# A change to a kernel

A Trainium2 kernel in Tile. Each change is traced through the code before it is run; then its result is given, and at the end why.

## The inputs

From the reference program:

~~~python
D_MODEL = 2048
BATCH = 1
SEQ = 256
DEPTH = 2
N_EVEN = (DEPTH + 1) // 2
N_ODD = DEPTH // 2
N_MEM = 256
ROPE_THETA = 500000.0
ROT_FRAC = 4
EPS = 1e-6
Q_BLOCK = 128
MLA_HEADS = 8
MLA_Q_RANK = 512
MLA_KV_RANK = 256
MLA_NOPE = 128
MLA_ROPE = 64
MLA_V = 128
MOBA_HEADS = 8
MOBA_DH = 128
MOBA_BLOCK = 256
MOBA_TOPK = 3
MOBA_QCHUNK = 32
SWA_HEADS = 16
SWA_KV_HEADS = 2
SWA_DH = 64
SWA_WINDOW = 128
DIL_HEADS = 6
DIL_DH = 128
DIL_PATTERNS = ((128, 1), (512, 4), (2048, 16))
MEM_HEADS = 4
MEM_DH = 128
MEMQ_W = MEM_HEADS * MEM_DH
EVEN_VW = MLA_HEADS * MLA_V + MOBA_HEADS * MOBA_DH + MEMQ_W
EVEN_SPLITS = (MLA_Q_RANK, MLA_KV_RANK, MLA_ROPE, 3 * MOBA_HEADS * MOBA_DH, MEMQ_W, EVEN_VW)
EVEN_IN = sum(EVEN_SPLITS)
ODD_VW = SWA_HEADS * SWA_DH + DIL_HEADS * DIL_DH + MEMQ_W
ODD_SPLITS = ((SWA_HEADS + 2 * SWA_KV_HEADS) * SWA_DH, 3 * DIL_HEADS * DIL_DH, MEMQ_W, ODD_VW)
ODD_IN = sum(ODD_SPLITS)
kernel_name = "hybrid_mla_moba_swa_dilated_memory"
def setup_inputs(seed: int = 0) -> dict:
    key = jax.random.key(seed)
    ks = jax.random.split(key, 20)
    def dense(k, shape):
        return jax.random.normal(k, shape, jnp.float32) * shape[-2] ** -0.5
    def gain(k, shape):
        return 1.0 + 0.02 * jax.random.normal(k, shape, jnp.float32)
    return {
        "x": jax.random.normal(ks[0], (BATCH, SEQ, D_MODEL), jnp.float32),
        "mem": jax.random.normal(ks[1], (BATCH, N_MEM, D_MODEL), jnp.float32),
        "ev_norm_g": gain(ks[2], (N_EVEN, D_MODEL)),
        "ev_w_in": dense(ks[3], (N_EVEN, D_MODEL, EVEN_IN)),
        "ev_q_norm_g": gain(ks[4], (N_EVEN, MLA_Q_RANK)),
        "ev_w_uq": dense(ks[5], (N_EVEN, MLA_Q_RANK, MLA_HEADS * (MLA_NOPE + MLA_ROPE))),
        "ev_kv_norm_g": gain(ks[6], (N_EVEN, MLA_KV_RANK)),
        "ev_w_ukv": dense(ks[7], (N_EVEN, MLA_KV_RANK, MLA_HEADS * (MLA_NOPE + MLA_V))),
        "ev_mem_norm_g": gain(ks[8], (N_EVEN, D_MODEL)),
        "ev_w_mem_kv": dense(ks[9], (N_EVEN, D_MODEL, 2 * MEMQ_W)),
        "ev_w_out": dense(ks[10], (N_EVEN, EVEN_VW, D_MODEL)),
        "od_norm_g": gain(ks[11], (N_ODD, D_MODEL)),
        "od_w_in": dense(ks[12], (N_ODD, D_MODEL, ODD_IN)),
        "od_sinks": 0.5 * jax.random.normal(ks[13], (N_ODD, SWA_HEADS), jnp.float32),
        "od_mem_norm_g": gain(ks[14], (N_ODD, D_MODEL)),
        "od_w_mem_kv": dense(ks[15], (N_ODD, D_MODEL, 2 * MEMQ_W)),
        "od_w_out": dense(ks[16], (N_ODD, ODD_VW, D_MODEL)),
        "final_norm_g": gain(ks[17], (D_MODEL,)),
    }
def setup_inputs(seed=0):
    import zlib
    import numpy as np
    out = dict(_drawn_inputs(seed))
    spreads = {}
    factors = {'ev_norm_g': 8.0,
     'ev_q_norm_g': 8.0,
     'ev_kv_norm_g': 8.0,
     'ev_mem_norm_g': 8.0,
     'od_norm_g': 8.0,
     'od_sinks': 180.256,
     'od_mem_norm_g': 8.0,
     'final_norm_g': 22.65}
    for name, (base, spread) in spreads.items():
        noise = np.random.default_rng([zlib.crc32(name.encode()), seed]).standard_normal(out[name].shape)
        drawn = base * np.exp(spread * noise) if base else spread * noise
        out[name] = __import__('jax').numpy.asarray(drawn.astype(out[name].dtype))
    for name, factor in factors.items():
        out[name] = (out[name] * factor).astype(out[name].dtype)
    return out
~~~

## The kernel

This version passes the check below. Parts that the changes do not touch are left out, as marked.

~~~python
from collections import deque
from contextlib import ExitStack
import numpy as np
import concourse.bass as bass
import concourse.tile as tile
from concourse import mybir
from concourse._compat import with_exitstack
F32 = mybir.dt.float32
F32R = mybir.dt.float32r
AF = mybir.ActivationFunctionType
OP = mybir.AluOpType
PSUM = bass.MemoryType.PSUM
DRAM = bass.MemoryType.DRAM
S = 256
D = 2048
EPS = 1e-6
NEG = -1e30
HB = 4
RB = 4
AHEAD = HB - 1
NQK = 11
NBIG = 4
NSPL = 4
XIN, XSQ, MSQ = 9, 16, 24
LEAD = 32
WCOLS, BCOL = 1088, 24
def _cols(start, n=128):
    return np.arange(start, start + n)
class Grp:
    def __init__(self, kind, parts, order=None):
        self.kind, self.parts = kind, parts
        if kind == "b":
            if order is None:
                (_, cols, kt, _), = parts
                order = [(0, m, k) for m in range(len(cols)) for k in range(kt)]
            self.order = order
            assert len(order) % 8 == 0
            self.sizes = [1024] * (len(order) // 8)
        else:
            self.mat, self.cols, self.kt, self.rows = parts[0]
            self.nc = len(self.cols)
            self.sizes = [2 * self.nc] * (self.kt // 2)
    def pack(self, mats):
        if self.kind == "a":
            w = mats[self.mat] if self.rows is None else mats[self.mat][self.rows]
            w = w[:, self.cols].reshape(self.kt // 2, 2, 128, self.nc)
            return w.transpose(0, 2, 1, 3).reshape(-1)
        out = np.empty((len(self.order), 128, 128), np.float32)
        for i, (mat, cols, kt, rows) in enumerate(self.parts):
            w = mats[mat] if rows is None else mats[mat][rows]
            w = w[:, np.concatenate(cols)].reshape(kt, 128, len(cols), 128)
            at = [j for j, t in enumerate(self.order) if t[0] == i]
            out[at] = w[[self.order[j][2] for j in at], :, [self.order[j][1] for j in at], :]
        return out.reshape(-1, 8, 128, 128).transpose(0, 2, 1, 3).reshape(-1)
# ... lines 55 to 57 left out
def _gate0(kt):
    return _cols(4416 + kt * 128)
def _rows1():
    r = []
    for k in KORD1:
        if k < 8:
            r.append(np.concatenate([_cols(k * 64, 64), _cols((k + 8) * 64, 64)]))
        else:
            r.append(_cols(k * 128))
    return np.concatenate(r)
def _gate1(kt):
    if kt < 8:
        return 4096 + np.concatenate([_cols(kt * 64, 64), _cols((kt + 8) * 64, 64)])
    return 4096 + _cols(kt * 128)
def _plan():
    p = []
    def add(name, kind, mat, cols, kt, rows=None, order=None):
        p.append((name, Grp(kind, [(mat, cols, kt, rows)], order)))
# ... lines 76 to 135 left out
NLAY = 1280
G_EV, G_EVM, G_OD, G_ODM, G_Q, G_KV = 0, 16, 32, 48, 64, 68
def _consts():
    f = np.float32
    def tab(rot):
        inv = (f(1.0) / (f(500000.0) ** (np.arange(0, rot, 2, dtype=f) / f(rot)))).astype(f)
        ang = (np.arange(S, dtype=f)[:, None] * inv[None, :]).astype(f)
        return np.cos(ang).T.astype(f), np.sin(ang).T.astype(f)
# ... lines 144 to 159 left out
    dist = qi - ki
    def blocks(m):
        return np.concatenate([m[0:128, 0:128], m[128:256, 0:256]], axis=1)
    l0[:, 512:896] = blocks(np.where(dist >= 0, f(0), f(NEG)))
    l1 = c[:, C_LAY + NLAY:]
    c16, s16 = tab(16)
    l1[:, 0:256] = 1.0
    for p in range(128):
        r = p % 64
        if r < 16:
            l1[p, 0:256] = c16[r % 8]
            l1[p, 256:512] = -s16[r % 8] if r < 8 else s16[r % 8]
    l1[:, 512:896] = blocks(np.where((dist >= 0) & (dist <= 127), f(0), f(NEG)))
    cnt = ((dist >= 0) & (dist <= 128)).astype(f) + ((dist >= 0) & (dist % 4 == 0)) \
        + ((dist >= 0) & (dist % 16 == 0))
    ln = np.log(np.maximum(cnt, 1.0).astype(np.float64)) * np.sqrt(128.0)
    l1[:, 896:1280] = blocks(np.where(cnt > 0, ln, NEG).astype(f))
    return c
@with_exitstack
def body(ctx, tc, xr, xT, memT, memr, wall, gains, fing, sinks, consts, out):
    nc = tc.nc
    plan = _plan()
    pers = ctx.enter_context(tc.tile_pool(name="pers", bufs=1))
    wp = ctx.enter_context(tc.tile_pool(name="wp", bufs=1))
    work = ctx.enter_context(tc.tile_pool(name="work", bufs=1))
    small = ctx.enter_context(tc.tile_pool(name="small", bufs=1))
    ps = ctx.enter_context(tc.tile_pool(name="ps", bufs=1, space=PSUM))
    dram = ctx.enter_context(tc.tile_pool(name="dram", bufs=1, space=DRAM))
    ctx.enter_context(tc.manual_schedule())
    class Free:
        def __init__(self, name, n, shape, pool=None, dt=F32):
            self.name = name
            self.free = deque((pool or pers).tile(shape, dt, name=f"{name}{i}") for i in range(n))
            self.low = n
        def get(self):
            assert self.free, f"no {self.name} left"
            t = self.free.popleft()
            self.low = min(self.low, len(self.free))
            return t
        def put(self, t):
            self.free.append(t)
    pers.tile([128, LEAD], F32, name="lead")
    bufA = pers.tile([128, 18, 512], F32R, name="bufA")
    bufB = pers.tile([128, 20, 512], F32R, name="bufB")
    cst = small.tile([128, C_LAY], F32, name="cst")
    lay = small.tile([128, NLAY], F32, name="lay")
    gn = small.tile([128, 70], F32, name="gn")
    snk = small.tile([128, 2, 16], F32, name="snk")
    ones = small.tile([128, 128], F32, name="ones")
    warm = small.tile([128, 2], F32, name="warm")
    mhalf = small.tile([128, 2], F32, name="mhalf")
    Rm = small.tile([128, 256], F32, name="Rm")
    rm = small.tile([128, 2], F32, name="rm")
    kpe = [None, bufA[:, 16, :], bufA[:, 17, :]]
    kc = [None, bufB[:, 16, :]]
    vz = small.tile([128, 2, 128], F32, name="vz")
    vzr = bufB[:, 19, :].rearrange("p (a s c) -> p a s c", a=2, s=2)
    qk = Free("qk", NQK, [128, 256])
    big = Free("big", NBIG, [128, 1024])
    vr = Free("vr", 2, [128, 1024], dt=F32R)
    spl = Free("spl", NSPL, [128, 512], dt=F32R)
    osg = qk
    banks = Free("at", 4, [128, 512], ps)
    ident = cst[:, C_ID:C_ID + 128]
    x1d = dram.tile([4, 128, 1024], F32, name="x1d")
    def wtile(tag, n=256, bufs=2):
        return (small if n < 256 else work).tile([128, n], F32, name=tag, tag=tag, bufs=bufs)
    sizes, offs, kinds = [], [], []
    first = {}
    o = 0
    for name, g in plan:
        first[name] = len(sizes)
        for s in g.sizes:
            sizes.append(s)
            kinds.append(g.kind)
            offs.append(o)
            o += 128 * s
    npieces = len(sizes)
    inserts = {}
    for j in range(4):
# ... lines 240 to 254 left out
    for i in range(npieces):
        stream += inserts.get(i, [])
        if i not in early:
            stream.append(("w", i))
    X, XB = {}, {}
    st8 = {"dma": 0, "use": 0, "inflight": 0}
    raws, splits = {}, {}
    def issue(it):
        if it[0] in "we":
            i = it[1]
            n = sizes[i]
            t = wp.tile([128, 1024], F32, name="raw", tag="raw", bufs=RB)
            src = bass.AP(tensor=wall.tensor, offset=wall.offset + offs[i], ap=[[n, 128], [1, n]])
            nc.sync.dma_start(t[:, :n], src)
            raws[it] = t
        elif it[0] in "mq":
            t = wp.tile([128, 1024], F32, name="raw", tag="raw", bufs=RB)
# ... lines 272 to 274 left out
        elif it[0] == "g":
            for h in range(4):
                t = qk.get()
                GF.append(t)
                nc.sync.dma_start(t, bass.AP(tensor=fing.tensor, offset=fing.offset + 256 * (4 * it[1] + h),
                                             ap=[[0, 128], [1, 256]]))
        elif it[0] == "c":
            nc.sync.dma_start(cst, consts[:, 0:C_LAY])
            nc.sync.dma_start(lay, consts[:, C_LAY:C_LAY + NLAY])
            nc.sync.dma_start(snk[:, 0, :], bass.AP(tensor=sinks.tensor, offset=sinks.offset, ap=[[0, 128], [1, 16]]))
        else:
            t = big.get()
            nc.sync.dma_start(t, (None, xr, x1d)[it[1]][it[2]])
            X[it[1], it[2]] = t.rearrange("p (t c) -> p t c", t=2)
            XB[it[1], it[2]] = t
    def dma_ahead():
        while st8["dma"] < len(stream):
            if st8["dma"] == 1:
                nc.sync.dma_start(gn, gains)
            it = stream[st8["dma"]]
            if it[0] in "wemq":
                if st8["inflight"] == RB:
                    return
                st8["inflight"] += 1
            issue(it)
            st8["dma"] += 1
    later = []
    def consume(it, late=False):
        if it[0] in "we":
# ... lines 304 to 309 left out
            else:
                c = BCOL if kinds[i] == "b" else 0
                hi, lo = (wp.tile([128, WCOLS], F32R, name=h, tag=h, bufs=HB)[:, c:c + 1024] for h in ("hi", "lo"))
            nc.scalar.activation(hi[:, :n], raw[:, :n], AF.Copy)
            splits[i] = (hi, lo)
            def sub():
                nc.vector.tensor_tensor(lo[:, :n], raw[:, :n], hi[:, :n].bitcast(F32), op=OP.subtract)
                st8["inflight"] -= 1
                dma_ahead()
# ... lines 319 to 322 left out
        elif it[0] == "m":
# ... lines 324 to 326 left out
            for k in range(4):
                kt = 4 * j + k
                m = raw[:, 256 * k:256 * (k + 1)]
                g = gn[:, gc + kt:gc + kt + 1]
                nc.scalar.activation(dst[:, kt, 0:256], m, AF.Copy, scale=g)
                nc.vector.scalar_tensor_tensor(dst[:, kt, 256:512], m, g, dst[:, kt, 0:256].bitcast(F32),
                                               op0=OP.mult, op1=OP.subtract)
# ... lines 334 to 341 left out
    GF, nsq = [], [0, 0]
    def ensure(n, late=False):
        n = min(n, npieces)
        while n not in splits and st8["use"] < len(stream) and (n < npieces):
            it = stream[st8["use"]]
            consume(it, late and it == ("w", n))
            st8["use"] += 1
            dma_ahead()
    def sumsq(acc, src, first):
        if first:
            nc.scalar.activation(acc, src, AF.Square)
        else:
            n = src.shape[-1]
            t = wtile("sq", 512, 1)
            nc.scalar.activation(t[:, 0:n], src, AF.Square)
            nc.vector.tensor_tensor(acc, acc, t[:, 0:n], op=OP.add)
    active, queue = [], deque()
    ctl = {"i": 0, "gap": 0, "pace": 5, "max": 4, "heads": 0}
    def launch(g):
        active.append(g)
    def head(g):
        ctl["heads"] += 1
        yield from g
        ctl["heads"] -= 1
    def run_bg():
        ctl["gap"] += 1
        if queue and ctl["heads"] < ctl["max"] and ctl["gap"] >= ctl["pace"]:
            active.append(head(queue.popleft()))
            ctl["gap"] = 0
        for g in list(active):
            try:
                next(g)
            except StopIteration:
                active.remove(g)
    mmring = deque()
    def mmtile():
        if len(mmring) == 4:
            mmring.popleft()["force"]()
        mmring.append({})
        return ps.tile([128, 512], F32, name="mm", tag="mm", bufs=4), mmring[-1]
    def g_evac(slots, evac):
        it = evac()
        left = [1]
        def force():
            if left:
                left.clear()
                for _ in it:
                    pass
        for r in slots:
            r["force"] = force
        yield
        while left:
            try:
                next(it)
# ... lines 396 to 399 left out
    def step(halves):
        i = ctl["i"]
        ensure(i)
        done = []
        halves(*splits[i], 0, done)
        while later:
            later.pop(0)()
        for g in done:
# ... lines 408 to 411 left out
        del splits[i]
        ensure(i + AHEAD, True)
        for g in done:
            launch(g)
        run_bg()
        ctl["i"] = i + 1
    pos = {"g": 0}
    def run(name, xv, evac):
# ... lines 420 to 423 left out
        if g.kind == "b":
# ... lines 425 to 427 left out
            def piece(chunk):
                def mm(hi, lo, half, done):
                    for s, (u, m, kt) in list(enumerate(chunk))[4 * half:4 * half + 4]:
# ... lines 431 to 435 left out
                        c = slice(128 * s, 128 * s + 128)
                        nc.tensor.matmul(p, hi[:, c], x, start=kt == 0, stop=False, skip_group_check=True)
                        nc.tensor.matmul(p[:, 0:256], lo[:, c], x[:, 0:256], start=False,
                                         stop=last, skip_group_check=True)
# ... lines 440 to 444 left out
        else:
            n = g.nc
            def piece(k0):
                def mm(hi, lo, half, done):
# ... lines 449 to 454 left out
                    for t in range(2):
                        p = cur[t][0][:, 0:n]
                        xh = x[:, 128 * t:128 * t + 128]
                        xl = x[:, 256 + 128 * t:256 + 128 * t + 128]
                        nc.tensor.matmul(p, xh, hi[:, w], start=kt == 0, stop=False, skip_group_check=True)
                        nc.tensor.matmul(p, xh, lo[:, w], start=False, stop=False, skip_group_check=True)
                        nc.tensor.matmul(p, xl, hi[:, w], start=False, stop=kt == g.kt - 1,
                                         skip_group_check=True)
                    if kt == g.kt - 1:
                        done.append(g_evac([cur[0][1], cur[1][1]], lambda: evac(0, [cur[0][0], cur[1][0]])))
# ... lines 465 to 467 left out
    def fold(p, o, R=None):
        t = wtile("tmp", bufs=2)
        nc.scalar.activation(t, p[:, 256:512], AF.Copy)
        yield
        nc.vector.tensor_tensor(o, p[:, 0:256], t, op=OP.add)
        if R is not None:
            nc.vector.tensor_tensor(o, o, R, op=OP.mult)
    def split(src, dst):
        hi, lo = (dst[:, 0], dst[:, 1]) if len(dst.shape) == 3 else (dst[:, 0:256], dst[:, 256:512])
        nc.scalar.activation(hi, src, AF.Copy)
        yield
        nc.vector.tensor_tensor(lo, src, hi.bitcast(F32), op=OP.subtract)
    SH16 = [(i + 16) % 32 for i in range(32)]
    SH8 = [i ^ 8 if i < 16 else i for i in range(32)]
    def rope(t, cs, sn, n, mask):
        sw = wtile("rope", bufs=1)
        nc.vector.stream_shuffle(sw[0:n], t[0:n], mask)
        nc.gpsimd.tensor_tensor(t[0:n], t[0:n], cs[0:n], op=OP.mult)
        nc.gpsimd.tensor_tensor(sw[0:n], sw[0:n], sn[0:n], op=OP.mult)
        def add():
            yield
            nc.vector.tensor_tensor(t[0:n], t[0:n], sw[0:n], op=OP.add)
        launch(add())
    def rope32(t):
        rope(t, cst[:, C_R32C:C_R32C + 256], cst[:, C_R32S:C_R32S + 256], 32, SH16)
    def rope_l(t, mask):
        rope(t, lay[:, 0:256], lay[:, 256:512], 128, mask)
    def rsqrt(s, n, r, w=2):
        nc.vector.tensor_scalar(s[:, 0:w], s[:, 0:w], 1.0 / n, EPS, op0=OP.mult, op1=OP.add)
        nc.gpsimd.tensor_tensor(s[:, 2:2 + w], s[:, 0:w], mhalf[:, 0:w], op=OP.pow)
        yield
        nc.vector.tensor_tensor(s[:, 4:4 + w], s[:, 2:2 + w], s[:, 2:2 + w], op=OP.mult)
        nc.vector.tensor_tensor(s[:, 4:4 + w], s[:, 4:4 + w], s[:, 0:w], op=OP.mult)
        nc.vector.tensor_scalar(s[:, 4:4 + w], s[:, 4:4 + w], -0.5, 1.5, op0=OP.mult, op1=OP.add)
        nc.vector.tensor_tensor(r, s[:, 4:4 + w], s[:, 2:2 + w], op=OP.mult)
    def g_bcast(col, pb, R):
        rb = wtile("rb", 256, 1)
        for t in range(2):
            nc.vector.tensor_scalar(rb[:, 128 * t:128 * t + 128], ones, col[:, t:t + 1], None, op0=OP.mult)
        yield
        yield
        yield
        for t in range(2):
            nc.tensor.matmul(pb[:, 128 * t:128 * t + 128], rb[:, 128 * t:128 * t + 128], ident,
                             start=True, stop=True)
        yield
        nc.scalar.activation(R, pb[:, 0:256], AF.Copy)
        banks.put(pb)
    def g_rms(acc, n, R):
        while not banks.free:
            yield
        pc = banks.get()
        for t in range(2):
            for h in range(2):
                nc.tensor.matmul(pc[:, t:t + 1], acc[:, 256 * h + 128 * t:256 * h + 128 * t + 128], ones[:, 0:1],
                                 start=h == 0, stop=h == 1)
        s = wtile("st", 8, 8)
        yield
        nc.vector.tensor_tensor(s[:, 0:2], pc[:, 0:2], rx, op=OP.mult)
        nc.vector.tensor_tensor(s[:, 0:2], s[:, 0:2], rx, op=OP.mult)
        yield from rsqrt(s, n, s[:, 6:8])
        nc.vector.tensor_tensor(s[:, 6:8], s[:, 6:8], rx, op=OP.mult)
        yield from g_bcast(s[:, 6:8], pc, R)
    def g_rows(u, acc, n, col, R):
        while nsq[u] < 4:
            yield
        yield
        yield from g_rstd(acc, col, n)
        yield
        while not banks.free:
            yield
        yield from g_bcast(col, banks.get(), R)
    def scaled_split(t, gcol, R, dst):
        g = gn[:, gcol:gcol + 1]
        nc.gpsimd.tensor_tensor(t, t, R, op=OP.mult)
        yield
        nc.scalar.activation(dst[:, 0:256], t, AF.Copy, scale=g)
        yield
        nc.vector.scalar_tensor_tensor(dst[:, 256:512], t, g, dst[:, 0:256].bitcast(F32),
                                       op0=OP.mult, op1=OP.subtract)
    def rowsq(src, acc):
        nc.scalar.activation(wtile("sq", 512, 1), src, AF.Square, accum_out=acc)
    def g_rstd(ss, r, n):
        s = wtile("st", 8, 8)
        nc.vector.tensor_reduce(s[:, 0:2], ss[:, :, 0:4], axis=mybir.AxisListType.X, op=OP.add)
        yield from rsqrt(s, n, r)
    def g_xnorm(xi, r, dst, flag):
        def quarter(j):
            xn = X.pop((xi, j))
            for t in range(2):
                nc.vector.tensor_scalar(xn[:, t, :], xn[:, t, :], r[:, t:t + 1], None, op0=OP.mult)
            for _ in range(4):
                yield
            while len(banks.free) < 2:
                yield
            bs = [banks.get(), banks.get()]
            for h in range(2):
                for k in range(2):
                    for t in range(2):
                        c = 256 * h + 128 * k
                        nc.tensor.transpose(bs[h][:, 256 * k + 128 * t:256 * k + 128 * t + 128],
                                            xn[:, t, c:c + 128], ident)
            big.put(XB.pop((xi, j)))
            yield
            for h in range(3):
                for k in range(2):
                    kt = 4 * j + 2 * h + k
                    if h < 2:
                        nc.scalar.activation(dst[:, kt, 0:256], bs[h][:, 256 * k:256 * k + 256], AF.Copy,
                                             scale=gn[:, G_OD + kt:G_OD + kt + 1])
                    if h > 0:
                        kt -= 2
                        nc.vector.scalar_tensor_tensor(
                            dst[:, kt, 256:512], bs[h - 1][:, 256 * k:256 * k + 256], gn[:, G_OD + kt:G_OD + kt + 1],
                            dst[:, kt, 0:256].bitcast(F32), op0=OP.mult, op1=OP.subtract)
                        flag.append(kt)
                if h > 0:
                    banks.put(bs[h - 1])
                if h < 2:
                    yield
        for j in range(4):
            launch(quarter(j))
            for _ in range(5):
                yield
    Y, SG, OT = {}, {}, {}
    def put_y(kt, y):
        dst, done = Y["buf"][:, kt, :], Y["done"]
        yield from split(y, dst)
        done.add(kt)
    def g_finish(kt, po):
        if kt in SG:
            sg = SG.pop(kt)
            y = wtile("y", bufs=1)
            nc.vector.tensor_tensor(y, po[:, 0:256], sg, op=OP.mult)
            osg.put(sg)
            banks.put(po)
            yield
            yield from put_y(kt, y)
        else:
            t = osg.get()
            nc.scalar.activation(t, po[:, 0:256], AF.Copy)
            banks.put(po)
            OT[kt] = t
    def g_gate(kt, gf):
        yield
        e = wtile("e", bufs=2)
        nc.scalar.activation(e, gf, AF.Tanh, scale=0.5)
        nc.scalar.activation(e, e, AF.Copy, bias=0.5, scale=0.5)
        yield
        if kt in OT:
            o_ = OT.pop(kt)
            nc.gpsimd.tensor_tensor(gf, gf, o_, op=OP.mult)
            y = wtile("y", bufs=1)
            nc.vector.tensor_tensor(y, gf, e, op=OP.mult)
            osg.put(o_)
            yield
            yield from put_y(kt, y)
        else:
            t = osg.get()
            nc.gpsimd.tensor_tensor(t, gf, e, op=OP.mult)
            SG[kt] = t
    def gate_evac(kts, R=None):
        def evac(m, p):
            gf = wtile("gf", bufs=2)
            yield from fold(p, gf, R)
            launch(g_gate(kts[m], gf))
        return evac
    CUTS3 = (slice(0, 128), slice(128, 384))
    CUTS2 = (slice(0, 256), slice(256, 512))
    def g_softmax(sc, cuts, mask, scale, sink, out):
        P = wtile("P", 512, 4)
        s = wtile("st", 8, 8)
        out.append(P)
        if mask is None:
            nc.vector.tensor_reduce(s[:, 0:2], sc.rearrange("p (t k) -> p t k", t=2),
                                    axis=mybir.AxisListType.X, op=OP.max)
        else:
            for t, c in enumerate(cuts):
                nc.vector.tensor_tensor_reduce(P[:, c], sc[:, c], mask[:, c], 1.0, -3.0e38, OP.add, OP.max,
                                               s[:, t:t + 1])
        if sink is None:
            nc.vector.tensor_scalar(s[:, 2:4], s[:, 0:2], -scale, None, op0=OP.mult)
        else:
            nc.vector.tensor_scalar(s[:, 2:4], s[:, 0:2], -scale, snk[:, 1, sink:sink + 1],
                                    op0=OP.mult, op1=OP.min)
        yield
        src = sc if mask is None else P
        for t, c in enumerate(cuts):
            nc.scalar.activation(P[:, c], src[:, c], AF.Exp, bias=s[:, 2 + t:3 + t], scale=scale,
                                 accum_out=s[:, 4 + t:5 + t])
        if sink is not None:
            nc.scalar.activation(s[:, 6:8], s[:, 2:4], AF.Exp, bias=snk[:, 0, sink:sink + 1])
        yield
        if sink is not None:
            nc.vector.tensor_tensor(s[:, 4:6], s[:, 4:6], s[:, 6:8], op=OP.add)
        nc.vector.reciprocal(s[:, 6:8], s[:, 4:6])
        yield
        c0, c1 = cuts
        nc.scalar.activation(P[:, c1], P[:, c1], AF.Copy, scale=s[:, 7:8])
        nc.vector.tensor_scalar(P[:, c0], P[:, c0], s[:, 6:7], None, op0=OP.mult)
        yield
        yield
        yield
    def g_transposed(P, pt, blocks, out):
        for dst, b in enumerate(blocks):
            nc.tensor.transpose(pt[:, 128 * dst:128 * dst + 128], P[:, 128 * b:128 * b + 128], ident)
        T = work.tile([128, 512], F32R, name="PT", tag="PT", bufs=2)
        n = 128 * len(blocks)
        if n == 512:
            while not spl.free:
                yield
            hi, lo = T, spl.get()
            out.append((hi, lo))
        else:
            hi, lo = T[:, 0:256], T[:, 256:512]
            out.append((hi, lo, P[:, 256:n]))
        m = hi.shape[-1]
        yield
        nc.scalar.activation(hi, pt[:, 0:m], AF.Copy)
        if m < n:
            nc.scalar.activation(P[:, m:n], pt[:, m:n], AF.Copy)
        yield
        nc.vector.tensor_tensor(lo, pt[:, 0:m], hi.bitcast(F32), op=OP.subtract)
        yield
        yield
    def g_split(raws, out):
        while len(spl.free) < len(raws):
            yield
        gs = []
        for t, r, c in raws:
            u = spl.get()
            out.append(u)
            gs.append(split(t[r, c:256], u.rearrange("p (s c) -> p s c", s=2)[r, :, c:256]))
        for g in gs:
            next(g)
        yield
        for g in gs:
            next(g, None)
        yield
        yield
    def mm3(o, q, k, q0, first=True, last=True):
        for i, (a, b) in enumerate(((0, 0), (0, 256), (256, 0))):
            nc.tensor.matmul(o, q[:, a + q0:a + q0 + 128], k[:, b:b + 256], start=first and i == 0,
                             stop=last and i == 2, skip_group_check=True)
    def mm1(o, q, k, first=True, last=True):
        nc.tensor.matmul(o, q[:, 0:128], k[:, 0:128], start=first, stop=last, skip_group_check=True)
    def pv3(po, v, T, st, sp):
        for i, (a, b) in enumerate(((0, 0), (0, 1), (1, 0))):
            nc.tensor.matmul(po, v[a], T[b], start=st and i == 0, stop=sp and i == 2, skip_group_check=True)
    def pv_causal(po, v, T, st=True, sp=True):
        pv3(po[:, 0:256], v[0:2], T[0:2], st, False)
        nc.tensor.matmul(po[:, 128:256], v[2], T[2], start=False, stop=sp, skip_group_check=True)
    class Val:
        def __init__(self, n, mem=False, u=None):
            self.n, self.ready, self.given = n, True, u is not None
            self.us = [u] if self.given else [vr.get() for _ in range(1 + mem)]
            self.parts = [(u[:, 0:512], u[:, 512:1024]) for u in self.us]
            self.second = None if mem else big.get()
        def head(self, c):
            c = slice(c, c + 128)
            return [v[:, c] for v in (*self.parts[0], self.second)]
        def both(self, c, t):
            return [v[:, c:c + 128] for v in self.parts[t]]
        def drop(self):
            self.n -= 1
            if self.n == 0:
                if not self.given:
                    for u in self.us:
                        vr.put(u)
                if self.second is not None:
                    big.put(self.second)
    ALL = slice(0, 128)
    def g_causal(kt, raws, pe, V, vo, mask, scale, free):
        R = []
        yield from g_split([(t, r, (128, 0, 128)[i]) for i, (t, r) in enumerate(raws)], R)
        while not banks.free:
            yield
        b = banks.get()
        mm1(b[:, 0:128], raws[0][0], raws[1][0], True, pe is None)
        if pe is not None:
            mm1(b[:, 0:128], raws[2][0], pe[0], False, True)
        mm3(b[:, 128:384], R[0], R[1], 128, True, pe is None)
        if pe is not None:
            mm3(b[:, 128:384], R[2], pe[1], 128, False, True)
        for t in R:
            spl.put(t)
        for t in free:
            qk.put(t)
        yield
        P, T = [], []
        yield from g_softmax(b, CUTS3, mask, scale, None, P)
        yield from g_transposed(P[0], b, (0, 1, 2), T)
        pv_causal(b, V.head(vo), T[0])
        V.drop()
        yield
        yield from g_finish(kt, b)
    def g_swa(j, q, kc, scale):
        B, P, T, R = [], [], [], []
        yield from g_split([(q, ALL, 128)], R)
        while len(banks.free) < 2:
            yield
        for s in range(2):
            B.append(banks.get())
        rows = slice(0, 64), slice(64, 128)
        for s, r in enumerate(rows):
            mm1(B[s][:, 0:128], q[r], kc[0][r])
        for s, r in enumerate(rows):
            mm3(B[s][:, 128:384], R[0][r], kc[1][r], 128)
        spl.put(R[0])
        qk.put(q)
        yield
        gs = [g_softmax(B[s], CUTS3, lay[:, 512:896], scale, j + 8 * s, P) for s in range(2)]
        for _ in range(6):
            for g in gs:
                next(g)
            yield
        gs = [g_transposed(P[s], B[s], (0, 1, 2), T) for s in range(2)]
        for _ in range(4):
            for g in gs:
                next(g)
            yield
        for s in range(2):
            pv_causal(B[0], (vzr[:, 0, s], vzr[:, 1, s], vz[:, s]), T[s], s == 0, s == 1)
        banks.put(B[1])
        yield
        yield from g_finish(j, B[0])
    def g_mem(kt, q, k, V, vo, layer1=False):
        lag = 0 if V.ready else 2 * (kt - 16)
        while not V.ready:
            yield
        for _ in range(lag):
            yield
        R = []
        yield from g_split([(q, ALL, 0), (k, ALL, 0)], R)
        qk.put(q)
        if layer1:
            qk.put(k)
        else:
            km_drop()
        while not banks.free:
            yield
        b = banks.get()
        for t in range(2):
            mm3(b[:, 256 * t:256 * t + 256], R[0], R[1], 128 * t)
        for t in R:
            spl.put(t)
        yield
        P, T = [], []
        yield from g_softmax(b, CUTS2, None, 128.0 ** -0.5, None, P)
        yield from g_transposed(P[0], b, (0, 2, 1, 3), T)
        for h in range(2):
            pv3(b[:, 0:256], V.both(vo, h), [t[:, 256 * h:256 * h + 256] for t in T[0]], h == 0, h == 1)
        spl.put(T[0][1])
        V.drop()
        yield
        yield from g_finish(kt, b)
    def after(n, g):
        for _ in range(n):
            yield
        yield from g
    def v_evac(V, c0=0, n=512, r=None):
        def evac(m, cur):
            src = [p[:, c0:c0 + n] for p in cur]
            hi, lo = (v[:, 0:n] for v in V.parts[0])
            for o, t in ((hi, 0), (V.second[:, 0:n], 1)):
                if r is None:
                    nc.scalar.activation(o, src[t], AF.Copy)
                else:
                    nc.scalar.activation(o, src[t], AF.Copy, scale=r[:, t:t + 1])
            yield
            if r is None:
# ... lines 839 to 842 left out
    def vm_split(V, src):
        for t in range(2):
            nc.scalar.activation(V.parts[t][0], src[t], AF.Copy, scale=rm[:, t:t + 1])
        yield
        for t in range(2):
            hi, lo = V.parts[t]
            nc.vector.scalar_tensor_tensor(lo, src[t], rm[:, t:t + 1], hi.bitcast(F32), op0=OP.mult, op1=OP.subtract)
    nc.vector.memset(ones, 1.0)
    nc.scalar.activation(warm, ones[:, 0:2], AF.Exp)
    nc.gpsimd.memset(mhalf, -0.5)
    nc.gpsimd.memset(vz, 0.0)
    for i in range(2):
        nc.gpsimd.memset(kpe[1 + i][64 - 64 * i:128 - 64 * i].bitcast(F32), 0.0)
    dma_ahead()
    def xv(buf):
        return lambda kt: buf[:, kt, :]
    def nv(buf, flag):
        def x(kt):
            while kt not in flag:
                run_bg()
            return buf[:, kt, :]
        return x
    KM = [None] * 4
    KB = [big.get()]
    def km_evac(m, p):
        KM[m] = KB[0][:, 256 * m:256 * m + 256]
        yield from fold(p, KM[m])
    def km_drop():
        KB.append(None)
        if len(KB) == 5:
            big.put(KB[0])
    ss = small.tile([128, 2, 5], F32, name="ss")
    ssm = small.tile([128, 2, 4], F32, name="ssm")
    Rx = small.tile([128, 256], F32, name="Rx")
    Rc = small.tile([128, 256], F32, name="Rc")
    rx = small.tile([128, 2], F32, name="rx")
    QM = [None] * 4
    rflag = []
    def g_r0():
        yield from g_rows(0, ss, D, rx, Rx)
        rflag.append(1)
    def g_m0():
        yield from g_rows(1, ssm, D, rm, Rm)
        while len(VM) < 2:
            yield
        for h in range(4):
# ... lines 889 to 896 left out
    VM = []
    def vm0_evac(m, cur):
        t = big.get()
        for i in range(2):
            nc.scalar.activation(t[:, 512 * i:512 * i + 512], cur[i], AF.Copy)
        yield
        VM.append(Val(4, True))
        VM[0].ready = False
        VM.append(t)
    launch(g_r0())
    launch(g_m0())
    for _ in range(2):
# ... lines 909 to 913 left out
    def qm0_evac(m, p):
        QM[m] = qk.get()
        yield from fold(p, QM[m])
        launch(g_q0(m))
    def g_q0(m):
        while not rflag:
            yield
        yield
        nc.vector.tensor_tensor(QM[m], QM[m], Rx, op=OP.mult)
        queue.append(after(3, g_mem(YM + m, QM[m], KM[m], VM[0], 128 * m)))
    def qm_evac(m, p):
        QM[m] = qk.get()
        yield from fold(p, QM[m])
        queue.append(after(3, g_mem(YM + m, QM[m], KM[m], VM[0], 128 * m, True)))
    Y["buf"], Y["done"] = bufB, set()
    YM = 16
    run("qm0", xv(bufA), qm0_evac)
    CR = [None] * 6
# ... lines 932 to 934 left out
        for _ in range(3):
# ... lines 936 to 939 left out
        gs = [scaled_split(CR[m], gc + i, Rc, bufB[:, 8 + m, :]) for i, m in enumerate(ms)]
# ... lines 941 to 947 left out
    HALF = slice(0, 64), slice(64, 128)
    def g_kpe(t):
        gs = [split(t[r], kpe[1 + i][r]) for i, r in enumerate(HALF)]
        for g in gs:
            next(g)
        yield
        for g in gs:
            next(g, None)
        yield
        nc.scalar.activation(t[HALF[1], 128:256], t[HALF[1], 0:128], AF.Copy)
        for i, r in enumerate(HALF):
            nc.gpsimd.memset(t[HALF[1 - i], 128 * i:128 * i + 128], 0.0)
# ... lines 960 to 982 left out
    QN, QR, KN = [None] * 8, [None] * 4, [None] * 8
    causal = lay[:, 512:896]
    def mla_group(g):
        V = Val(4)
        h0 = 4 * g
        run(f"ukvv{g}", ckv, v_evac(V))
        def kn(m, p):
            KN[h0 + m] = qk.get()
            yield from fold(p, KN[h0 + m])
# ... lines 992 to 1012 left out
    for g in range(2):
        V = Val(4)
        run(f"bv{g}", xv(bufA), v_evac(V, r=rx))
        KH = {}
        def kq_evac(base, V=V, KH=KH):
            def evac(m, p):
                h = base + m // 2
                t = qk.get()
                yield from fold(p, t, Rx)
                rope32(t)
                KH[m] = t
                if m % 2:
                    queue.append(after(3, g_causal(8 + h, [(t, ALL), (KH[m - 1], ALL)], None, V, 128 * (h % 4), causal,
                                                   128.0 ** -0.5, [t, KH[m - 1]])))
            return evac
        run(f"bqk{g}", xv(bufA), kq_evac(4 * g))
    run("gC0", xv(bufA), gate_evac(range(8, 16), Rx))
    def yv(order):
        buf, done = Y["buf"], Y["done"]
        def x(k):
            kt = order[k]
            while kt not in done:
                run_bg()
            return buf[:, kt, :]
        return x
    def wo_evac(xi, j):
        def evac(m, cur):
            x = X[xi, j]
            for t in range(2):
                nc.vector.tensor_tensor(x[:, t, :], cur[t], x[:, t, :], op=OP.add)
            yield
            for t in range(2):
                rowsq(x[:, t, :], ss[:, t, j:j + 1])
            if xi == 1:
                nc.sync.dma_start(x1d[j], XB[xi, j])
            else:
                for t in range(2):
                    final_gain(x[:, t, :], x[:, t, :], j)
        return evac
    def final_gain(o, x, j):
        for h in range(2):
            c = slice(256 * h, 256 * h + 256)
            nc.gpsimd.tensor_tensor(o[:, c], x[:, c], GF[2 * j + h], op=OP.mult)
# ... lines 1056 to 1061 left out
    def g_x1():
        yield
        yield
        yield from g_rstd(ss, rx, D)
        yield from g_xnorm(1, rx, bufB, x1flag)
    launch(g_x1())
    def km1_evac(m, p):
        KM[m] = qk.get()
        yield from fold(p, KM[m])
        yield
        nc.vector.tensor_tensor(KM[m], KM[m], Rm, op=OP.mult)
    run("mk1", xv(bufA), km1_evac)
    VM[:] = [Val(4, True)]
    run("mv1", xv(bufA), lambda m, cur: vm_split(VM[0], cur))
    Y["buf"], Y["done"] = bufA, set()
    YM = 14
    run("qm1", nv(bufB, x1flag), qm_evac)
    V0 = Val(3, u=bufB[:, 17:19, :].rearrange("p a b -> p (a b)"))
    v0_evac = v_evac(V0, 128, 384)
    nc.scalar.activation(bufB[:, 19, :], cst[:, 0:512], AF.Copy, scale=0.0)
    def v1a_evac(m, cur):
        yield from v0_evac(m, cur)
        for s in range(2):
            c = slice(64 * s, 64 * s + 64)
            nc.vector.tensor_copy(vz[:, s, c], cur[1][:, c])
            nc.vector.tensor_copy(vzr[:, 0, s, c], cur[0][:, c])
            nc.vector.tensor_tensor(vzr[:, 1, s, c], cur[0][:, c], vzr[:, 0, s, c].bitcast(F32), op=OP.subtract)
    run("v1a", xv(bufB), v1a_evac)
    def kc_evac(m, p):
        t = kc[0] = qk.get()
        yield from fold(p, t)
        rope_l(t, SH8)
        launch(after(3, split(t, kc[1])))
    def qc_evac(j):
        def evac(m, p):
            t = qk.get()
            yield from fold(p, t)
            rope_l(t, SH8)
            queue.append(after(3, g_swa(j, t, kc, 64.0 ** -0.5)))
        return evac
# ... lines 1102 to 1108 left out
    KD = {}
    def d_evac(h):
        def evac(m, p):
            t = qk.get()
            yield from fold(p, t)
            rope32(t)
            KD[m] = t
            if m % 2:
                queue.append(after(3, g_causal(8 + h, [(t, ALL), (KD[m - 1], ALL)], None, V0 if h < 3 else V1,
                                               128 * (h % 3), lay[:, 896:1280], 128.0 ** -0.5,
                                               [t, KD[m - 1]])))
        return evac
    for h in range(6):
        run(f"d{h}", xv(bufB), d_evac(h))
        if h < 3:
            run(f"g1{8 + h}", xv(bufB), gate_evac([4 + h]))
    qk.put(kc[0])
    run("gC1", xv(bufB), gate_evac((7, 8, 9, 10, 11, 12, 13)))
    for j in range(3):
        run(f"wo1{j}", yv(KORD1), wo_evac(2, j))
    def g_last(t, p, lag):
        for _ in range(lag):
            yield
        x = X[2, 3][:, t, :]
        s = wtile("st", 8, 8)
        q = wtile("P", 512, 4)
        lo, hi = slice(0, 256), slice(256, 512)
        for c in (lo, hi):
            nc.vector.tensor_tensor(x[:, c], p[:, c], x[:, c], op=OP.add)
        nc.scalar.activation(q[:, lo], x[:, lo], AF.Square, accum_out=ss[:, t, 3:4])
        nc.vector.tensor_tensor_reduce(q[:, hi], x[:, hi], x[:, hi], 1.0, 0.0, OP.mult, OP.add, ss[:, t, 4:5])
        nc.vector.tensor_reduce(s[:, 0:1], ss[:, t, :], axis=mybir.AxisListType.X, op=OP.add)
        yield
        a, b, u = s[:, 0:1], s[:, 1:2], s[:, 2:3]
        nc.vector.tensor_scalar(a, a, 1.0 / D, EPS, op0=OP.mult, op1=OP.add)
        nc.gpsimd.tensor_tensor(b, a, mhalf[:, 0:1], op=OP.pow)
        yield
        nc.vector.scalar_tensor_tensor(u, b, a, b, op0=OP.mult, op1=OP.mult)
        nc.vector.tensor_scalar(u, u, -0.5, 1.5, op0=OP.mult, op1=OP.add)
        r = rx[:, t:t + 1]
        nc.vector.tensor_tensor(r, u, b, op=OP.mult)
        yield
        def leave(j, c, e):
            o = X[2, j][:, t, c]
            if j == 3:
                for h in range(c.start // 256, c.stop // 256):
                    k = slice(256 * h, 256 * h + 256)
                    nc.vector.scalar_tensor_tensor(x[:, k], x[:, k], r, GF[6 + h], op0=OP.mult, op1=OP.mult)
            elif e is nc.scalar:
                nc.scalar.activation(o, o, AF.Copy, scale=r)
            else:
                nc.vector.tensor_scalar(o, o, r, None, op0=OP.mult)
            (nc.sync if e is nc.vector else nc.scalar).dma_start(
                out[j][:, 512 * t + c.start:512 * t + c.stop], o)
# ... lines 1163 to 1168 left out
    y1 = yv(KORD1)
    n = len(plan[-1][1].sizes)
    for t in range(2):
        p, slot = mmtile()
        slot["force"] = lambda: None
        for i in range(n):
            ensure(npieces - n + i)
            hi, lo = splits[npieces - n + i]
            for h in range(2):
# ... lines 1178 to 1180 left out
                xl = x[:, 256 + 128 * t:256 + 128 * t + 128]
                nc.tensor.matmul(p, xh, hi[:, w], start=i + h == 0, stop=False, skip_group_check=True)
                nc.tensor.matmul(p, xh, lo[:, w], start=False, stop=False, skip_group_check=True)
                nc.tensor.matmul(p, xl, hi[:, w], start=False, stop=i + h == n, skip_group_check=True)
                while later:
                    later.pop(0)()
                if h:
                    ensure(npieces - n + i + AHEAD, True)
                run_bg()
        if t == 0:
            launch(g_last(0, p, 2))
    while active:
        run_bg()
    for _ in g_last(1, p, 0):
        pass
def _t_layout(a):
    return np.ascontiguousarray(a.T.reshape(4, 4, 128, S).transpose(0, 2, 1, 3).reshape(4, 128, 4 * S))
def _row_layout(a):
    return np.ascontiguousarray(a.reshape(2, 128, 4, 512).transpose(2, 1, 0, 3).reshape(4, 128, 1024))
def kernel(**inputs):
# ... lines 1201 to 1220 left out
    args = [nc.dram_tensor("in_" + k, v.shape, mybir.dt.from_np(v.dtype), kind="ExternalInput").ap()
            for k, v in arrays.items()]
    args.append(nc.dram_tensor("out", (4, 128, 4 * S), F32, kind="ExternalOutput").ap())
# ... lines 1224 to 1229 left out
~~~

## The check

Each version is built for the chip and then run in the instruction-level simulator with its race detector on. The run must end, and the outputs must be finite and agree with the reference within bounds. A version can fail by a data race, a semaphore race, a deadlock, NaN or inf, wrong values, a read of memory that it has not written, or a refusal by the build. The simulator fills memory that was never written with NaN and refuses most reads of bytes that still belong to an earlier tile. Tile gives a tile its slot at its first write; tiles of one tag take their slots in the order in which the code first writes them, while other ready work may be reordered; a deadlock over slots is found when the kernel is built.

## Change 1, to the kernel above

~~~diff
--- before.py
+++ after.py
@@ -18,11 +18,12 @@
 HB = 4
 RB = 4
 AHEAD = HB - 1
-NQK = 11
+NQK = 17
 NBIG = 4
 NSPL = 4
 XIN, XSQ, MSQ = 9, 16, 24
 LEAD = 32
+WAIT = 10
 WCOLS, BCOL = 1088, 24
 def _cols(start, n=128):
     return np.arange(start, start + n)
@@ -356,14 +357,23 @@
             nc.scalar.activation(t[:, 0:n], src, AF.Square)
             nc.vector.tensor_tensor(acc, acc, t[:, 0:n], op=OP.add)
     active, queue = [], deque()
-    ctl = {"i": 0, "gap": 0, "pace": 5, "max": 4, "heads": 0}
+    ctl = {"i": 0, "gap": 0, "pace": 5, "max": 4, "heads": 0, "tick": 0, "meet": -1}
     def launch(g):
         active.append(g)
     def head(g):
         ctl["heads"] += 1
         yield from g
         ctl["heads"] -= 1
+    def g_call():
+        ctl["meet"] = ctl["tick"] + 1
+        yield
+    def g_meet():
+        for _ in range(WAIT):
+            if ctl["meet"] == ctl["tick"]:
+                return
+            yield
     def run_bg():
+        ctl["tick"] += 1
         ctl["gap"] += 1
         if queue and ctl["heads"] < ctl["max"] and ctl["gap"] >= ctl["pace"]:
             active.append(head(queue.popleft()))
@@ -521,7 +531,7 @@
             for h in range(2):
                 nc.tensor.matmul(pc[:, t:t + 1], acc[:, 256 * h + 128 * t:256 * h + 128 * t + 128], ones[:, 0:1],
                                  start=h == 0, stop=h == 1)
-        s = wtile("st", 8, 8)
+        s = wtile("st", 8, 16)
         yield
         nc.vector.tensor_tensor(s[:, 0:2], pc[:, 0:2], rx, op=OP.mult)
         nc.vector.tensor_tensor(s[:, 0:2], s[:, 0:2], rx, op=OP.mult)
@@ -548,7 +558,7 @@
     def rowsq(src, acc):
         nc.scalar.activation(wtile("sq", 512, 1), src, AF.Square, accum_out=acc)
     def g_rstd(ss, r, n):
-        s = wtile("st", 8, 8)
+        s = wtile("st", 8, 16)
         nc.vector.tensor_reduce(s[:, 0:2], ss[:, :, 0:4], axis=mybir.AxisListType.X, op=OP.add)
         yield from rsqrt(s, n, r)
     def g_xnorm(xi, r, dst, flag):
@@ -635,8 +645,8 @@
     CUTS3 = (slice(0, 128), slice(128, 384))
     CUTS2 = (slice(0, 256), slice(256, 512))
     def g_softmax(sc, cuts, mask, scale, sink, out):
-        P = wtile("P", 512, 4)
-        s = wtile("st", 8, 8)
+        P = wtile("P", 512, 5)
+        s = wtile("st", 8, 16)
         out.append(P)
         if mask is None:
             nc.vector.tensor_reduce(s[:, 0:2], sc.rearrange("p (t k) -> p t k", t=2),
@@ -671,7 +681,7 @@
     def g_transposed(P, pt, blocks, out):
         for dst, b in enumerate(blocks):
             nc.tensor.transpose(pt[:, 128 * dst:128 * dst + 128], P[:, 128 * b:128 * b + 128], ident)
-        T = work.tile([128, 512], F32R, name="PT", tag="PT", bufs=2)
+        T = work.tile([128, 512], F32R, name="PT", tag="PT", bufs=4)
         n = 128 * len(blocks)
         if n == 512:
             while not spl.free:
@@ -743,6 +753,7 @@
         while not banks.free:
             yield
         b = banks.get()
+        yield from g_call()
         mm1(b[:, 0:128], raws[0][0], raws[1][0], True, pe is None)
         if pe is not None:
             mm1(b[:, 0:128], raws[2][0], pe[0], False, True)
@@ -756,7 +767,9 @@
         yield
         P, T = [], []
         yield from g_softmax(b, CUTS3, mask, scale, None, P)
+        yield from g_meet()
         yield from g_transposed(P[0], b, (0, 1, 2), T)
+        yield from g_meet()
         pv_causal(b, V.head(vo), T[0])
         V.drop()
         yield
@@ -768,6 +781,7 @@
             yield
         for s in range(2):
             B.append(banks.get())
+        yield from g_call()
         rows = slice(0, 64), slice(64, 128)
         for s, r in enumerate(rows):
             mm1(B[s][:, 0:128], q[r], kc[0][r])
@@ -781,13 +795,16 @@
             for g in gs:
                 next(g)
             yield
+        yield from g_meet()
         gs = [g_transposed(P[s], B[s], (0, 1, 2), T) for s in range(2)]
         for _ in range(4):
             for g in gs:
                 next(g)
             yield
         for s in range(2):
-            pv_causal(B[0], (vzr[:, 0, s], vzr[:, 1, s], vz[:, s]), T[s], s == 0, s == 1)
+            pv3(B[0][:, 0:256], (vzr[:, 0, s], vzr[:, 1, s]), T[s][0:2], s == 0, False)
+        for s in range(2):
+            nc.tensor.matmul(B[0][:, 128:256], vz[:, s], T[s][2], start=False, stop=s == 1, skip_group_check=True)
         banks.put(B[1])
         yield
         yield from g_finish(j, B[0])
@@ -1130,8 +1147,8 @@
         for _ in range(lag):
             yield
         x = X[2, 3][:, t, :]
-        s = wtile("st", 8, 8)
-        q = wtile("P", 512, 4)
+        s = wtile("st", 8, 16)
+        q = wtile("P", 512, 5)
         lo, hi = slice(0, 256), slice(256, 512)
         for c in (lo, hi):
             nc.vector.tensor_tensor(x[:, c], p[:, c], x[:, c], op=OP.add)
~~~

### Trace

1. Hunks in diff order.
   - `NQK = 17`: six more `[128, 256]` F32 tiles in `pers`, shared with `osg`. `WAIT = 10` is new.
   - `ctl` gains `tick` and `meet`. `g_call` and `g_meet` are trace-time generators, and `run_bg` advances `tick`.
   - `st` goes from 8 to 16 slots in `g_rms`, `g_rstd`, `g_softmax` and `g_last`.
   - `P` goes from 4 to 5 slots in `g_softmax` and `g_last`; `PT` goes from 2 to 4.
   - `g_causal`: one `g_call` after `banks.get()`, and two `g_meet`.
   - `g_swa`: one `g_call`, one `g_meet`, and the second-half matmuls of both heads moved behind both `pv3` calls.

2. Can `g_meet` hang the trace? `for _ in range(WAIT)` yields at most ten times and then falls through. `ctl["meet"]` starts at -1, and `tick` is at least 1 when a head runs. No semaphore is involved; only the instruction order changes. Closed by the loop bound.

3. Does the `g_swa` reorder break accumulation? Before, the order was head 0 `pv3`, head 0 `v[2]`, head 1 `pv3`, head 1 `v[2]`. Now it is both `pv3` calls, then both `v[2]` matmuls. The first `pv3` has `st` true at s=0, i=0, over columns 0 to 255 of `B[0]`. All later ones have `start=False` and add, as the Trainium skill's PSUM page states for set bits. Columns 128 to 255 receive the same terms. `stop=s == 1` falls on the last matmul. `T[s][2]` is `P[:, 256:n]`, written by the ScalarE copy in `g_transposed` before this point. The sum is unchanged apart from rounding order.

4. Do `P` tiles outnumber their slots while heads wait longer? A `P` is first written in `g_softmax` and last read by the `v[2]` matmul, or in a memory head by the transposes. Each causal or memory head holds one bank and one `P`; each SWA head holds two banks and two `P`. `banks` has four tiles, and a bank goes back only after those reads are traced. So at most four `P` tiles are live among heads, against 5 slots. `g_last` adds short-lived ones, with its first call after nearly all heads. The bank count closes it.

5. Same question for `PT`. `T` is first written at `nc.scalar.activation(hi, ...)` and last read in the PV matmuls. With the second `g_meet` in `g_causal`, one `T` may live ten ticks longer. Each `T` again pairs with a held bank, so four at most, against `bufs=4`. The `st` ring of 16 covers four heads with up to two tiles each, plus norms.

6. Does `g_call`'s yield expose operands? `R` stays out of `spl` until `spl.put(t)` after the matmuls, and `raws` stay out of `qk` until `qk.put(t)`. Held one tick longer, not released early. The bank taken before `g_call` is also held. No early reuse here.

7. Space. Growth is 6·1024 (qk) + 2048 (`P`) + 2·2048 (`PT`) + about 256 (`st`) = 12,544 bytes per partition, so the sum is formed for the old version.
   - `pers`: lead 128, `bufA` 36,864, `bufB` 40,960, qk 11,264, big 16,384, vr 8,192, spl 8,192 = 121,984.
   - `wp`: raw 4·4096 = 16,384, `hi` and `lo` 2·4·1088·4 = 34,816; total 51,200.
   - `work`, the tags printed: tmp 2048, rope 1024, rb 1024, sq 2048, y 1024, e 2048, gf 2048, P 8192, PT 4096 = 23,552.
   - `small`: lay 5120, vz, Rm, Rx, Rc 4096, ones 512, gn, snk, st and minor ones about 900, `cst` at least 512 columns = 2048. At least about 12,600.
   - Old total is at least about 209,300 bytes; the new one is at least about 221,900.

8. Against what limit? The Trainium skill's SBUF page gives 224 KiB active less 16 KiB of descriptor scratch, about 208 KiB = 212,992 usable. The old version fits, on the printed figures with at most some 3.5 KiB to spare. The new one exceeds the figure by about 8.9 KiB. It would fit only if less scratch were reserved: 229,376 is not reached. The `kernel` lines that create the program object are left out, so whether the scratch is reduced is not visible. On the printed figures the allocation does not fit.

9. Do the trace-time free lists hold under longer heads? Two SWA heads take all four banks. Head A calls at tick 0, matmuls at 1, softmax from 2 to 7, and reaches `g_meet` at 8. If the next head calls before tick 7, the match `meet == tick` is missed, and no third SWA head can obtain two banks, so A may wait its ten ticks. SWA throughput may then fall to about two heads per 24 ticks. The `d` runs keep queueing pairs of qk tiles behind them, and gates hold `SG` tiles in the same pool. `assert self.free, f"no {self.name} left"` guards qk, vr and big. Whether 17 suffices depends on the left-out plan and runs.

10. `qk.put(kc[0])` follows the `d` and first gate runs. Could a queued SWA head still need `kc[0]`? Its `mm1` reads `kc[0][r]` at head start. If heads lag that far, a later `qk.get()` would overwrite the tile, giving finite wrong numbers. The `qc` runs are left out, so the lag cannot be fixed; it remains possible only.

11. Weighing. The reordered matmuls, `P` and `PT` rings are closed by the accumulation flags and by the four banks. The space sum is the fault met first and does not depend on any schedule: roughly 217 KiB against about 208 KiB. The `Free` assertions would also stop the build, and a late read of `kc[0]` ranks third. The main doubt is the unseen construction of the program object, which may free the scratch. If it does, the riskiest access is `mm1(B[s][:, 0:128], q[r], kc[0][r])`. The forecast is a refusal by the build for lack of SBUF space.

Verdict before the run: the build refuses it (chance of passing: 42 in 100).

### Result

The version deadlocked.

~~~text
DeadlockException: Deadlock detected!
Tile y_2271 (needed by I-2272, InstTensorTensor from kernel.py::611) is waiting for a slot of tag 'y' (without tag= or offset=, a tile's tag is its name) of pool 'work' (bufs=1); all of that tag's slots are held by y_2269.
Tile raw_2311 (needed by I-2312, InstDMACopy from kernel.py::269) is waiting for a slot of tag 'raw' (without tag= or offset=, a tile's tag is its name) of pool 'wp' (bufs=4); all of that tag's slots are held by raw_2128, raw_2180, raw_2221, raw_2267.
Tile mm_2334 (needed by I-2335, InstMatmult from kernel.py::447) is waiting for a slot of tag 'mm' (without tag= or offset=, a tile's tag is its name) of pool 'ps' (bufs=4); all of that tag's slots are held by mm_2196, mm_2215, mm_2261, mm_2284.
If the tiles on a line above must be live at the same time, raise bufs= for their tag or give some of them another tag.
  line 1241, in kernel: with tile.TileContext(nc) as tc:
~~~

## Trying a fix

The first line names the fault: tag `y` has one slot, `y_2269` holds it, and `y_2271` is wanted by I-2272, the product in `g_finish`. The numbers leave room for one instruction between these tiles, so the second product is traced before the first tile's readers. `split` traces those after the `yield` in `g_finish`: the ScalarE copy, then, a tick later, the VectorE subtraction. The second product stands ahead of that subtraction on VectorE. The `raw` and `mm` lines are likely consequences. The change's `g_meet` calls likely set it off by bringing heads to `g_finish` in one tick. A repair must give every product its own storage until `split` ends. The tile in `sg` can take it without adding space; the same slip in `g_gate` is mended through `o_`.

~~~diff
--- before.py
+++ after.py
@@ -608,10 +608,9 @@
         if kt in SG:
             sg = SG.pop(kt)
-            y = wtile("y", bufs=1)
-            nc.vector.tensor_tensor(y, po[:, 0:256], sg, op=OP.mult)
+            nc.vector.tensor_tensor(sg, po[:, 0:256], sg, op=OP.mult)
+            banks.put(po)
+            yield
+            yield from put_y(kt, sg)
             osg.put(sg)
-            banks.put(po)
-            yield
-            yield from put_y(kt, y)
         else:
             t = osg.get()
@@ -628,9 +627,8 @@
             o_ = OT.pop(kt)
             nc.gpsimd.tensor_tensor(gf, gf, o_, op=OP.mult)
-            y = wtile("y", bufs=1)
-            nc.vector.tensor_tensor(y, gf, e, op=OP.mult)
+            nc.vector.tensor_tensor(o_, gf, e, op=OP.mult)
+            yield
+            yield from put_y(kt, o_)
             osg.put(o_)
-            yield
-            yield from put_y(kt, y)
         else:
             t = osg.get()
~~~

Tag `y` disappears, so no wait for its slot remains, and 1024 bytes per partition are freed. Each product owns its `osg` tile until both reads in `split` are traced. Up to four heads, and any finishing gates, keep one of the 17 `qk` tiles two ticks longer, so the `Free` assertion is the new risk. The space total and a late read of `kc[0]` may still be hidden. Passing is more likely than not. Chance of passing: 66 in 100.

The patched version passed the check.

The run confirms that the patched version builds and agrees with the reference; it was not run on a chip. It cures the fault: a product no longer waits for a shared slot. The cause's "must give every product its own storage" is too strong, since a trace-time lock could have serialised them. The price is `osg` tiles held two ticks longer. The `g_gate` edit is untested alone; `rope` and `rb` also keep one slot across a `yield`.

## Why change 1 failed

The deciding rule is that, where an engine keeps its instructions in traced order, a write that waits for a slot cannot stand ahead of the read on that engine that would free it. It comes from the message and the slot count of `y`; that Vector work is held in traced order is suggested by the name `manual_schedule()` and fits the deadlock. Before, heads started at least five ticks apart and no `g_meet` released several at once, which made an overlap less likely without excluding it. That `g_meet` brought the two products together is inferred.

On a chip. The build stops while the instructions are being ordered, so no program exists and nothing reaches a chip.

The trace in hindsight. Step 2 is right that the ten-trip bound of `g_meet` keeps the trace from hanging. It went wrong in stopping there with "only the instruction order changes", since instruction order is what decides a one-slot tag. Steps 4 and 5 counted live tiles for the enlarged tags `P`, `PT` and `st`; step 7 added up the bytes of `y`, but no step asked whether the one slot of `y = wtile("y", bufs=1)`, which the diff left alone, is enough. Laying `g_finish`, `put_y` and `split` out tick by tick, for two heads released together, would have shown the fault.

The refusal forecast in steps 8 and 11 does not follow. The patched version gives back only 1,024 of the roughly 8,900 bytes (8.7 KiB, not 8.9) by which step 8 puts the total over, and it builds, so the limit of 212,992 bytes, with the 16 KiB reserve taken from the Trainium skill's SBUF page, did not bind here. Step 11's claim that the `Free` assertions would stop the build is wrong: they run during tracing, and the message comes on leaving `TileContext`. Step 10's worry about `qk.put(kc[0])` gave no wrong values in the patched version, which leaves that line alone.

To carry over. When a change shifts the ticks on which background generators run, check every tag they write afterwards, including tags the diff does not touch. For each, see whether a write can come while all `bufs` slots are held, and stand on its engine ahead of the last use that would free a slot, or ahead of work which that use waits for.
